# A change to a kernel

A Trainium2 kernel in raw Bass. Each change is traced through the code before it is run; then its result is given, and at the end why.

## The inputs

From the reference program:

~~~python
D_MODEL = 1024
BATCH = 1
SEQ = 256
DEPTH = 1
DA_HEADS = 4
DA_HEAD_DIM = 64
DA_WIDTH = DA_HEADS * 2 * DA_HEAD_DIM
SB_HEADS = 8
SB_HEAD_DIM = 64
SB_WIDTH = SB_HEADS * SB_HEAD_DIM
ROPE_THETA = 10000.0
Q_BLOCK = 128
IN_SIZES = (DA_WIDTH, DA_WIDTH, DA_WIDTH, SB_WIDTH, SB_WIDTH, SB_WIDTH, D_MODEL, D_MODEL)
IN_WIDTH = 3 * DA_WIDTH + 3 * SB_WIDTH + 2 * D_MODEL
N_EXPERTS = 32
TOP_K = 4
D_FF = D_MODEL
SWIGLU_LIMIT = 7.0
SWIGLU_ALPHA = 1.702
MOE_BLOCK = 256
NORM_EPS = 1e-5
kernel_name = "hybrid_diffattn_stickbreak_moe"
_drawn_inputs = setup_inputs
def setup_inputs(seed: int = 0) -> dict:
    key = jax.random.key(seed)
    ks = jax.random.split(key, 24)
    f32 = jnp.float32
    L, D, E, F = DEPTH, D_MODEL, N_EXPERTS, D_FF
    def nrm(k, shape, scale):
        return jax.random.normal(k, shape, f32) * scale
    return {
        "x": nrm(ks[0], (BATCH, SEQ, D), 1.0),
        "norm_mix_g": 1.0 + nrm(ks[1], (L, D), 0.01),
        "w_in": nrm(ks[2], (L, D, IN_WIDTH), D ** -0.5),
        "lambda_q1": nrm(ks[3], (L, DA_HEAD_DIM), 0.1),
        "lambda_k1": nrm(ks[4], (L, DA_HEAD_DIM), 0.1),
        "lambda_q2": nrm(ks[5], (L, DA_HEAD_DIM), 0.1),
        "lambda_k2": nrm(ks[6], (L, DA_HEAD_DIM), 0.1),
        "da_subln_g": 1.0 + nrm(ks[7], (L, 2 * DA_HEAD_DIM), 0.01),
        "w_da_out": nrm(ks[8], (L, DA_WIDTH, D), DA_WIDTH ** -0.5),
        "w_sb_out": nrm(ks[9], (L, SB_WIDTH, D), SB_WIDTH ** -0.5),
        "w_o": nrm(ks[10], (L, D, D), D ** -0.5),
        "norm_ffn_g": 1.0 + nrm(ks[11], (L, D), 0.01),
        "w_router": nrm(ks[12], (L, D, E), D ** -0.5),
        "b_router": nrm(ks[13], (L, E), 0.01),
        "w_gate": nrm(ks[14], (L, E, D, F), D ** -0.5),
        "b_gate": nrm(ks[15], (L, E, F), 0.01),
        "w_up": nrm(ks[16], (L, E, D, F), D ** -0.5),
        "b_up": nrm(ks[17], (L, E, F), 0.01),
        "w_down": nrm(ks[18], (L, E, F, D), F ** -0.5),
        "b_down": nrm(ks[19], (L, E, D), 0.01),
        "norm_final_g": 1.0 + nrm(ks[20], (D,), 0.01),
    }
def setup_inputs(seed=0):
    import zlib
    import numpy as np
    out = dict(_drawn_inputs(seed))
    spreads = {}
    factors = {'lambda_q2': 25.781,
     'da_subln_g': 3.667,
     'b_gate': 21.592,
     'b_up': 31.649,
     'b_down': 51.857,
     'norm_final_g': 200.0,
     'norm_ffn_g': 3.603,
     'b_router': 2.703}
    for name, (base, spread) in spreads.items():
        noise = np.random.default_rng([zlib.crc32(name.encode()), seed]).standard_normal(out[name].shape)
        drawn = base * np.exp(spread * noise) if base else spread * noise
        out[name] = __import__('jax').numpy.asarray(drawn.astype(out[name].dtype))
    for name, factor in factors.items():
        out[name] = (out[name] * factor).astype(out[name].dtype)
    return out
~~~

## The kernel

This version passes the check below. Parts that the changes do not touch are left out, as marked.

~~~python
from contextlib import ExitStack
import numpy as np
import concourse.bass as bass
import concourse.mybir as mybir
from concourse.alu_op_type import AluOpType as ALU
F32 = mybir.dt.float32
BF16 = mybir.dt.bfloat16
I32 = mybir.dt.int32
ACT = mybir.ActivationFunctionType
AX = mybir.AxisListType
P = 128
T = 256
NT = T // P
D = 1024
KC = D // P
HD = 64
HEADS = 8
DA_HEADS = 4
W512 = 512
E = 32
FF = 1024
TOP_K = 4
SLOTS = T // 4
ROUNDS = T // SLOTS
PAIRS = E // 2
PAIRS_PER_ITER = 2
ITERS = PAIRS // PAIRS_PER_ITER
SLOTS_AT_ALL = 12
SLOT_COLS = 4096
HEAD_RING = 8
HEAD_LOADS = 14
# ... lines 32 to 37 stand in the diff
LAMBDA_INIT = 0.2
LIMIT = 7.0
# ... lines 40 to 43 left out
C_ID, C_ROPE, C_IOTA, C_TRI, C_ONE, C_MDA, C_MSB, C_KEEP = 0, 128, 640, 704, 832, 960, 1216, 1344
# ... lines 45 to 64 left out
    def __init__(self, engine, semaphore, base=0):
        self.engine, self.semaphore, self.base, self.n = engine, semaphore, base, 0
    def step(self, instruction):
        instruction.then_inc(self.semaphore, 1)
        self.n += 1
    def settle(self):
        self.engine.wait_ge(self.semaphore, self.base + self.n)
QB, KB, VB, QA, KA, VA, GA0, GA1, GB0, GB1 = range(10)
STEP_OF_SLOT = [QB, KB, VB, QA, KA, VA, GA0, GA1, GB0, GB1]
STEP_SLOT = {QB: 0, KB: 1, VB: 2, QA: 3, KA: 4, VA: 5, GA0: 6, GA1: 7, GB0: 8, GB1: 9}
STEP_COLS = {QA: 0, KA: 512, VA: 1024, QB: 1536, KB: 2048, VB: 2560, GA0: 3072, GA1: 3584, GB0: 4096, GB1: 4608}
DVE_STEPS_PER_ITER = 4
SC_PER_PAIR = 4
SC_AHEAD = SC_PER_PAIR - 1
# ... lines 79 to 85 stand in the diff
        def sb(name, cols, dt=F32):
            return ctx.enter_context(nc.sbuf_tensor(name, [P, cols], dt))
        def sem(name):
            return ctx.enter_context(nc.semaphore(name))
        ring = sb("ring", SLOTS_AT_ALL * SLOT_COLS)
        def whole(s):
            at = SLOT_OF.index(s)
            return ring[:, at * SLOT_COLS:(at + 1) * SLOT_COLS]
# ... lines 94 to 98 left out
        xT_r = sb("xT", D)
        g_r = sb("g", D)
        r_va = sb("region_va", D)
        def carve(region, start, cols):
            return region[:, start:start + cols]
        r_kv = carve(whole(8), 0, 2048)
# ... lines 105 to 107 left out
        r_w = carve(whole(9), 0, 3072)
        r_wt = carve(whole(9), 3072, 768)
        r_qa = carve(whole(10), 0, 2048)
        r_ka = carve(whole(10), 2048, 1024)
        r_o = carve(whole(10), 3072, 1024)
        r_a1 = carve(whole(11), 0, 2048)
        r_a2 = carve(whole(11), 2048, 2048)
        r_ob = xT_r[:, :]
        r_tb = g_r[:, :]
        ident = sb("ident", P)[:, :]
        iota = sb("iota", SLOTS)[:, :]
# ... lines 119 to 121 left out
        g_ffn = sb("g_ffn", KC)
        g_sub = sb("g_sub", 1)
        br = sb("br", E)
# ... lines 125 to 135 stand in the diff
        mixT = hT
        g_s = o_s = g_r[:, :]
        u_s = sg_s = r_va[:, :]
        qbT = r_a2[:, 0:1024].rearrange("p (c t) -> p c t", c=4)
        sga = r_a2[:, :].rearrange("p (c t) -> p c t", c=KC)
        hTr = [r[:, :].rearrange("p (c t) -> p c t", c=KC) for r in (xT_r, g_r)]
        xT = xT_r[:, :].rearrange("p (c s) -> p c s", c=KC)
# ... lines 143 to 165 left out
        ssq, table_junk, std, rstd = (small[:, 2 * k:2 * k + 2] for k in range(4))
# ... lines 167 to 172 left out
        c2 = small[:, 80:88].rearrange("p (h a) -> p h a", a=2)
        ossq, orstd = small[:, 88:96], small[:, 96:104]
# ... lines 175 to 180 stand in the diff
        gx = sb("gx", NT * E)[:, :].rearrange("p (a n) -> p a n", a=NT)
        rkx = sb("rkx", NT * NEXT)[:, :].rearrange("p (a n) -> p a n", a=NT)
        sel_r, gs_r, gT_r = sb("sel", NT * P), sb("gs", NT * P), sb("g_T", NT * P)
        s_sel = sel_r[:, :].rearrange("p (a s) -> p a s", a=NT)
# ... lines 185 to 196 left out
        sq_junk = r_va[:, 0:W512].bitcast(BF16)
        ones_row = sb("ones_row", E)[:, :]
        ps = ctx.enter_context(nc.psum_tensor("ps", [P, 8 * W512], F32))
        def bank(b, n=1):
            return ps[:, b * W512:(b + n) * W512]
        def pair_bank(q):
            return 2 * (q % 2)
# ... lines 204 to 211 stand in the diff
        ld_lam, ld_gsub, ld_router = sem("ld_lam"), sem("ld_gsub"), sem("ld_router")
        ld_bd4, ld_gfin, ld_bias, ld_bias3 = sem("ld_bd4"), sem("ld_gfin"), sem("ld_bias"), sem("ld_bias3")
        ld_gffn = sem("ld_gffn")
        stored = sem("stored")
# ... lines 216 to 218 left out
        squared, summed, sum_spread, rooted, hg_ready, h_ready = (sem(n) for n in (
            "squared", "summed", "sum_spread", "rooted", "hg_ready", "h_ready"))
        lam_dot, lam_exp = sem("lam_dot"), sem("lam_exp")
        step_done = sem("step_done")
# ... lines 223 to 230 left out
        yb_done, ya_done, mix_ready, wo_done, x1 = (sem(n) for n in ("yb_done", "ya_done", "mix_ready", "wo_done", "x1"))
        tx_done, hTr_dve, hTr_act, rt_done = (sem(n) for n in ("tx_done", "hTr_dve", "hTr_act", "rt_done"))
        std2_ready, neg_top, bias_ready, ex_ready, mask_ready, rk_done = (sem(n) for n in (
            "std2_ready", "neg_top", "bias_ready", "ex_ready", "mask_ready", "rk_done"))
        g4_ready, g4_done, gates_T_ready, rank_moved = (sem(n) for n in (
# ... lines 236 to 242 stand in the diff
            "ht_done", "hT_ready", "down_done", "o_ready", "sc_done", "y_added"))
        fin_std, fin_done, fin_done0, fin_g, fin_bias_ready = (sem(n) for n in (
# ... lines 245 to 254 stand in the diff
                    with engine.Fori(0, ITERS) as i:
                        body(i, r * ITERS + i)
            return rounds
# ... lines 258 to 269 stand in the diff
                sp_.dma_start(iota, const_d[:, C_IOTA:C_IOTA + SLOTS]).then_inc(ld_const, 16)
                sp_.dma_start(r_w[:, 2304:2304 + C_END - C_KEEP], const_d[:, C_KEEP:C_END]).then_inc(ld_const2, 16)
                for w, b in enumerate((b_gate, b_up)):
                    sp_.dma_start(braw[:, w, :], b.rearrange("e (q n) -> (e q) n", n=BQ)).then_inc(ld_bias, 16)
# ... lines 274 to 277 left out
            def later_loads():
                sp_.dma_start(br[:, :], b_router[0].partition_broadcast(P)).then_inc(ld_router, 16)
                sp_.dma_start(wr3, w_router.rearrange("(c p) e -> p c e", c=KC)).then_inc(ld_router, 16)
                sp_.wait_ge(bias_parts, 5)
                for k in range(3):
# ... lines 283 to 307 stand in the diff
                sp_.dma_start(whole(SLOT_OF[p]), experts_v[row][:, cols]
                              ).then_inc(unit_loaded[m] if odd else slot_loaded[SLOT_OF[p]], 16)
# ... lines 310 to 318 left out
            def load_iteration(i, it, closing=False):
                for q in range(PAIRS_PER_ITER):
                    if i is None and q == 0:
                        continue
# ... lines 323 to 329 stand in the diff
                        for p in (2 * m, 2 * m + 1):
                            sp_.wait_ge(load_used, n * LOADS_PER_PAIR + p + 1)
                            if n == PAIRS - 1 and p == LOADS_PER_PAIR - 1:
                                load_last(row)
                            else:
# ... lines 335 to 341 stand in the diff
            sp_.wait_ge(rt_done, 2)
            sp_.dma_start(bd4, b_down4).then_inc(ld_bd4, 16)
            load_iteration(None, 0)
            with sp_.Fori(1, ITERS - 1) as i:
# ... lines 346 to 352 stand in the diff
                    cols = slice(half * W512, (half + 1) * W512)
                    sp_.wait_ge((fin_done0, fin_done)[a], half + 1)
                    sp_.dma_start(out_d[a * P:(a + 1) * P, cols], x3[:, a, cols]).then_inc(stored, 16)
            sp_.wait_ge(stored, 16 * 2 * NT)
# ... lines 357 to 381 left out
        def _(act):
            own = Steps(act, act_own)
            act.dma_start(ident, const_d[:, C_ID:C_ID + P]).then_inc(ld_id, 16)
            def root(a, b):
                return nc.scalar.activation(std[:, a:b], ssq[:, a:b], ACT.Sqrt, scale=1.0 / D, bias=eps)
# ... lines 387 to 397 stand in the diff
                act.wait_ge(step_done, i + 1)
            def pair_banks(i):
                return ps[:, (i % 2) * 2 * W512:((i % 2) * 2 + 2) * W512]
            wait_step(KB)
# ... lines 402 to 465 left out
            def router_input(a, b):
                act.wait_ge(tx_done, 2 * a + b + 1)
                act.wait_ge(ld_router, 16 * 2)
                act.wait_ge(ld_gffn, 16)
                for c in range(4):
                    last = nc.scalar.activation(hTr[a][:, 4 * b + c, :], bank(4 + 2 * a + b)[:, c * P:(c + 1) * P],
                                                ACT.Copy, scale=g_ffn[:, 4 * b + c:4 * b + c + 1])
                last.then_inc(hTr_act, 1)
            act.wait_ge(x1, 1)
            nc.scalar.activation(sq_junk, x3[:, 0, :], ACT.Square, accum_out=ssq[:, 0:1]).then_inc(ssq2_ready, 1)
            act.wait_ge(ssq2_ready, 1)
            root(0, 1).then_inc(std2_ready, 1)
            router_input(0, 1)
            act.wait_ge(x1, 2)
# ... lines 480 to 490 stand in the diff
                act.wait_ge(neg_top, a + 1)
                nc.scalar.activation(ex[:, a, :], lg[:, a, :], ACT.Exp, bias=rt[:, 4 + a:5 + a]).then_inc(ex_ready, 1)
            act.wait_ge(g4_done, 1)
            nc.scalar.copy(gates_T, bank(5)[:, 0:P]).then_inc(gates_T_ready, 1)
            def expert_iteration(i, it):
                for q in range(PAIRS_PER_ITER):
                    n = it * PAIRS_PER_ITER + q
                    first, second = pair_bank(q), pair_bank(q + 1)
                    act.wait_ge(g_clipped, n + 1)
                    nc.scalar.activation(sg_s, g_s, ACT.Sigmoid, scale=ALPHA).then_inc(sig_ready, 1)
                    act.wait_ge(gt_done, n + 1)
                    nc.scalar.copy(g_T, bank(first)[:, 0:T]).then_inc(gt_ready, 1)
                    for b in range(2):
                        act.wait_ge(ht_done, n * 2 + b + 1)
                        nc.scalar.copy(hTm[:, 4 * b:4 * b + 4, :],
                                       bank(second + b).rearrange("p (c s) -> p c s", c=4)).then_inc(hT_ready, 1)
                    for b in range(2):
                        if b == 0:
                            act.wait_ge(down_done, n + 1)
                        else:
                            act.wait_ge(load_used, it * LOADS_PER_ITER + LOADS_PER_PAIR * (q + 2))
                        nc.scalar.copy(o_s[:, b * W512:(b + 1) * W512], bank(first + b)).then_inc(o_ready, 1)
# ... lines 513 to 527 left out
            for half in range(2):
                cols = slice(half * W512, (half + 1) * W512)
                act.wait_ge(fin_g, half + 1)
                nc.scalar.activation(x3[:, 0, cols], xg[:, cols], ACT.Copy,
                                     scale=rstd[:, 0:1]).then_inc(fin_done0, 1)
# ... lines 533 to 545 stand in the diff
            dve.wait_ge(hg_ready, KC)
            for b in range(2):
                nc.vector.tensor_tensor(hT[:, 4 * b:4 * b + 4, :], hg[:, 4 * b:4 * b + 4, :],
                                        inv_rms.unsqueeze(1).to_broadcast([P, 4, T]), ALU.mult).then_inc(h_ready, 1)
# ... lines 550 to 562 left out
            def wait_step(i):
                dve.wait_ge(step_done, i + 1)
# ... lines 565 to 571 stand in the diff
            dve.wait_ge(const_cast, 1)
# ... lines 573 to 683 left out
            def residual(a, halves):
                dve.wait_ge(ld_x[a], 16)
                for half in halves:
                    cols = slice(half * W512, (half + 1) * W512)
                    last = nc.vector.tensor_tensor(x3[:, a, cols], bank(2 * a + half), x3[:, a, cols], ALU.add)
                last.then_inc(x1, 1)
            def router_input(a, b):
                dve.wait_ge(tx_done, 2 * a + b + 1)
                dve.wait_ge(ld_router, 16 * 2)
                dve.wait_ge(ld_gffn, 16)
                nc.vector.tensor_tensor(hTr[a][:, 4 * b:4 * b + 4, :],
# ... lines 695 to 700 stand in the diff
                own.settle()
# ... lines 702 to 726 left out
            router_input(0, 0)
            inverse_root(0)
# ... lines 729 to 739 stand in the diff
            dve.wait_ge(rk_done, 1)
            own.step(nc.vector.scalar_tensor_tensor(
                out=rkx[:, :, 0:E], in0=bank(4)[:, 0:2 * E].rearrange("p (a e) -> p a e", a=NT), scalar=1.0,
                in1=mask, op0=ALU.add, op1=ALU.mult))
            own.settle()
# ... lines 745 to 756 stand in the diff
                    nc.vector.tensor_tensor(xT[:, 4 * b:4 * b + 4, :],
                                            bank(banks + b).rearrange("p (c s) -> p c s", c=4),
                                            g_ffn[:, 4 * b:4 * b + 4].unsqueeze(2).to_broadcast([P, 4, P]),
                                            ALU.mult).then_inc(xT_ready, 1)
# ... lines 761 to 780 left out
            own.settle()
            own.step(nc.vector.tensor_reduce(rt[:, 11:12], nrd, AX.X, ALU.add))
# ... lines 783 to 789 stand in the diff
                    pair = i * PAIRS_PER_ITER + q
                    first, second = pair_bank(q), pair_bank(q + 1)
                    dve.wait_ge(load_used, it * LOADS_PER_ITER + LOADS_PER_PAIR * (q + 1) + 4)
# ... lines 793 to 803 left out
                    dve.wait_ge(load_used, it * LOADS_PER_ITER + LOADS_PER_PAIR * (q + 1) + 8)
                    steps.step(nc.vector.tensor_scalar(u_s, bank(second, 2), LIMIT, -LIMIT, ALU.min, ALU.max))
# ... lines 806 to 820 stand in the diff
                    dve.wait_ge(sc_done, rounds * (SC_PER_PAIR * PAIRS) + 2 * a + half)
                    nc.vector.tensor_tensor(x3[:, a, cols], bank(Y_B + 2 * a + half), x3[:, a, cols],
                                            ALU.add).then_inc(y_added, 1)
# ... lines 824 to 832 left out
            for a in range(NT):
# ... lines 834 to 838 left out
                for half in range(2):
                    cols = slice(half * W512, (half + 1) * W512)
                    nc.vector.scalar_tensor_tensor(out=x3[:, a, cols], in0=x3[:, a, cols], scalar=rstd[:, a:a + 1],
                                                   in1=gfin[:, cols], op0=ALU.mult, op1=ALU.mult).then_inc(fin_done, 1)
        @block.tensor
# ... lines 844 to 860 stand in the diff
                        for c in range(KC):
# ... lines 862 to 883 stand in the diff
                    for c, rows, z in pair:
                        mm(z[:, 0:T], kbT[rows, c, 0:P], qbT[rows, c, :], start=True, stop=True)
# ... lines 886 to 893 left out
            def stick_values(g):
                pe.wait_ge(sb_a, g + 1)
                for hh in (0, 2):
                    pair = [(j, 4 * g + j, bank(4)[j % 2 * HD:(j % 2 + 1) * HD, (j // 2) * T:(j // 2 + 1) * T])
# ... lines 898 to 900 left out
                    for j, h, o in pair:
# ... lines 902 to 908 stand in the diff
            stick_scores(0)
# ... lines 910 to 995 left out
            def router_transposes(a, halves):
                for b in halves:
                    for c in range(4):
# ... lines 999 to 1009 stand in the diff
                pe.wait_ge(mix_ready, j // 2 + 1)
# ... lines 1011 to 1037 stand in the diff
            pe.wait_ge(mask_ready, 2)
            mm(r[:, E:2 * E], one_b[:, :], mask_b[:, 0, :], start=True, stop=False)
# ... lines 1040 to 1042 left out
            def gather(banks, chunks):
                for c in chunks:
                    for a in range(NT):
                        last = mm(bank(banks + c // 4)[:, (c % 4) * P:(c % 4 + 1) * P], x3[:, a, c * P:(c + 1) * P],
                                  s_sel[:, a, :], start=a == 0, stop=a == NT - 1)
                    if c % 4 == 3:
                        last.then_inc(gat_done, 1)
                return last
# ... lines 1051 to 1062 left out
            def expert_iteration(i, it, opening=False, closing=False):
                for q in range(PAIRS_PER_ITER):
                    n = it * PAIRS_PER_ITER + q
                    first_pair, last_pair = opening and q == 0, closing and q == PAIRS_PER_ITER - 1
# ... lines 1067 to 1075 stand in the diff
                            pe.wait_ge(unit_loaded[m // 2], (n + 1) * 16)
                        return whole(s).rearrange("p (c k n) -> p c k n", k=2, c=2)
# ... lines 1078 to 1100 left out
                    def transpose_gates():
                        pe.wait_ge(gs_ready, n + 1)
# ... lines 1103 to 1116 stand in the diff
                        for c in range(4 * b, 4 * b + 4):
# ... lines 1118 to 1124 stand in the diff
                            rows = slice(k * SLOTS, (k + 1) * SLOTS)
                            last = mm(bank(first + half)[rows, :], hTm[:, 2 * m + c, rows],
# ... lines 1127 to 1160 left out
            expert_iteration(0, 0, opening=True)
# ... lines 1162 to 1168 stand in the diff
def by_partition(w, cols):
    return np.ascontiguousarray(w[:, cols].reshape(-1, P, cols.stop - cols.start).transpose(1, 0, 2)).reshape(P, -1)
def head_weights(a):
    out = np.empty((HEAD_LOADS, P, SLOT_COLS), np.float32)
    for n, step in enumerate(STEP_OF_SLOT):
# ... lines 1174 to 1190 stand in the diff
        out[:, w] = a[name].reshape(PAIRS, 2, 2, 4, P, D).transpose(0, 2, 4, 3, 1, 5)
    return out.reshape(PAIRS * UNITS * P, 2 * SLOT_COLS)
def kernel(**inputs):
# ... lines 1194 to 1199 left out
    def give(name, array):
        array = np.ascontiguousarray(array)
# ... lines 1202 to 1208 stand in the diff
    give("w_router", a["w_router"])
# ... lines 1210 to 1222 left out
~~~

## The check

Each version is built for the chip and then run in the instruction-level simulator with its race detector on. The run must end, and the outputs must be finite and agree with the reference within bounds. A version can fail by a data race, a semaphore race, a deadlock, NaN or inf, wrong values, a read of memory that it has not written, or a refusal by the build. The simulator fills memory that was never written with NaN and refuses most reads of bytes that still belong to an earlier tile. The race detector takes semaphore waits and drains, with what follows from them, as order. Queue order serves between TensorE's matmuls and transposes, except in the row-tile case below; on another engine it does not order a compute instruction's write after an earlier compute instruction's read, whatever the distance. It also counts as data races, when nothing orders them, two engines on one PSUM bank and 32-partition quadrant, reads included; two matmuls from different row tiles of one tiling mode into one bank and quadrant; and two Pool instructions in which different Q7 cores both read or both write the same 16 partitions, the cores being counted from each operand's start partition. A wait on an engine's compute instruction covers its earlier compute instructions. Most reads of SBUF or PSUM bytes last written under another tensor's name are refused, padding included.

## Change 1, to the kernel above

~~~diff
--- before.py
+++ after.py
@@ -32,6 +32,7 @@
 LOADS_PER_PAIR = 12
 LOADS_PER_ITER = PAIRS_PER_ITER * LOADS_PER_PAIR
 ROWS2 = 2 * D
+FIRST_COLS = T + W512
 NEXT = E + 2
 BQ = FF // (P // E)
 NORM_EPS = 1e-5
@@ -79,7 +80,7 @@
 SLOT_OF = [6, 7, 0, 8, 1, 9, 2, 3, 10, 4, 5, 11]
 assert sorted(SLOT_OF) == list(range(SLOTS_AT_ALL))
 UNITS = LOADS_PER_PAIR // 2
-def build(nc, x_d, xT_d, lam_q1, lam_k1, lam_q2, lam_k2, subln_g, norm_ffn_g, w_router, b_router, b_gate, b_up,
+def build(nc, x_d, first_d, lam_q1, lam_k1, lam_q2, lam_k2, subln_g, norm_ffn_g, w_router, b_router, b_gate, b_up,
           b_down4, norm_final_g, head_d, experts_d, const_d, out_d):
     ctx = ExitStack()
     with ctx:
@@ -125,11 +126,16 @@
         bias3 = sb("bias3", 2 * D, BF16)[:, :].rearrange("p (w n) -> p w n", w=2)
         small = sb("small", 112)
         x3 = x_t[:, :].rearrange("p (a n) -> p a n", a=NT)
-        g_mix = carve(whole(10), 0, KC)
-        x_in = carve(whole(10), KC, 2048).rearrange("p (c t) -> p c t", c=KC)
-        ones = carve(r_ka, 512, P)
-        squares = r_a2[:, :]
-        sums, roots = carve(r_kv, 0, T), carve(r_kv, T, T)
+        assert SLOT_OF.index(4) == SLOT_OF.index(10) + 1
+        first = ring[:, SLOT_OF.index(10) * SLOT_COLS:SLOT_OF.index(10) * SLOT_COLS + KC + KC * FIRST_COLS]
+        g_mix = first[:, 0:KC]
+        first_c = first[:, KC:KC + KC * FIRST_COLS].rearrange("p (c n) -> p c n", c=KC)
+        x_in, w_first = first_c[:, :, 0:T], first_c[:, :, T:FIRST_COLS]
+        ones = carve(r_w, 2624, P)
+        squares = r_a2[:, :].rearrange("p (c t) -> p c t", c=KC)
+        pair_sums = [carve(r_kv, b * W512, W512) for b in range(2)]
+        sums = [carve(r_kv, 2 * W512 + b * T, T) for b in range(2)]
+        roots = carve(r_kv, 3 * W512, T)
         inv_rms = carve(r_wt, 512, T)
         hg = r_w[:, 0:2048].rearrange("p (c t) -> p c t", c=KC)
         hT = r_a1[:, :].rearrange("p (c t) -> p c t", c=KC)
@@ -175,6 +181,7 @@
         nrd = small[:, 104:108]
         eps = small[:, 108:109]
         ssq_half, root_bias = small[:, 109:110], small[:, 110:111]
+        ssq_third = small[:, 111:112]
         fin_ssq, fin_bias = ossq[:, 0:4], ossq[:, 4:6]
         fin_junk = r_va[:, :].bitcast(BF16)
         nr_i = sb("nr_i", 1, I32)
@@ -204,8 +211,7 @@
         Y_B = 4
         slot_loaded = [sem(f"slot_loaded{s}") for s in range(SLOTS_AT_ALL)]
         unit_loaded = [sem(f"unit_loaded{m}") for m in range(UNITS)]
-        first_cols, last_rows = [sem(f"first_cols{j}") for j in range(2)], sem("last_rows")
-        ld_xT = [sem(f"ld_xT{b}") for b in range(2)]
+        ld_first, last_rows = [sem(f"ld_first{c}") for c in range(KC)], sem("last_rows")
         load_used = sem("load_used")
         ld_x = [sem(f"ld_x{a}") for a in range(NT)]
         ld_id, ld_const, ld_const2 = sem("ld_id"), sem("ld_const"), sem("ld_const2")
@@ -236,7 +242,7 @@
             "g4_ready", "g4_done", "gates_T_ready", "rank_moved"))
         bias_parts, nr_ready, ssq1_ready, ssq2_ready = (sem(n) for n in (
             "bias_parts", "nr_ready", "ssq1_ready", "ssq2_ready"))
-        sel_ready, gat_done, xT_ready = (sem(n) for n in ("sel_ready", "gat_done", "xT_ready"))
+        sel_ready, oh_ready, gat_done, xT_ready = (sem(n) for n in ("sel_ready", "oh_ready", "gat_done", "xT_ready"))
         g_clipped, gs_ready, gt_done, gt_ready, sig_ready, act_ready = (sem(n) for n in (
             "g_clipped", "gs_ready", "gt_done", "gt_ready", "sig_ready", "act_ready"))
         ht_done, hT_ready, down_done, o_ready, sc_done, y_added = (sem(n) for n in (
@@ -245,10 +251,12 @@
             "fin_std", "fin_done", "fin_done0", "fin_g", "fin_bias_ready"))
         head_v = head_d.rearrange("(u p) n -> u p n", p=P)
         experts_v = experts_d.rearrange("(u p) n -> u p n", p=P)
-        def rounds_after_first(engine, body, before=None):
+        def rounds_after_first(engine, body, before=None, resume=None):
             engine.wait_ge(nr_ready, 1)
             rounds = engine.value_load(nr_i[0:1, 0:1], min_val=1, max_val=ROUNDS)
             with engine.If(rounds > 1):
+                if resume:
+                    resume()
                 with engine.Fori(1, rounds) as r:
                     if before:
                         before(r)
@@ -258,12 +266,11 @@
         block = ctx.enter_context(nc.Block())
         @block.sync
         def _(sp_):
-            def load_x_part(b):
-                lo, hi = (0, KC + 4 * T) if b == 0 else (KC + 4 * T, KC + KC * T)
-                sp_.dma_start(whole(10)[:, lo:hi], xT_d[:, lo:hi]).then_inc(ld_xT[b], 16)
-            def load_first(lo, hi, loaded):
-                cols = slice(lo * KC * P, hi * KC * P)
-                sp_.dma_start(whole(0)[:, cols], head_v[0][:, cols]).then_inc(loaded, 16)
+            def load_first():
+                for c in range(KC):
+                    lo = KC + c * FIRST_COLS if c else 0
+                    hi = KC + (c + 1) * FIRST_COLS
+                    sp_.dma_start(first[:, lo:hi], first_d[:, lo:hi]).then_inc(ld_first[c], 16)
             def small_loads():
                 sp_.dma_start(cst2, const_d[:, C_TRI:C_KEEP]).then_inc(ld_const, 16)
                 sp_.dma_start(rope_t, const_d[:, C_ROPE:C_ROPE + 2 * T]).then_inc(ld_const, 16)
@@ -283,25 +290,20 @@
                     for q in range(P // E):
                         sp_.dma_start(bias3[k * E:(k + 1) * E, :, q * BQ:(q + 1) * BQ],
                                       bpart[k][q:P:P // E, :, :]).then_inc(ld_bias3, 16)
-            for n in range(HEAD_LOADS):
+            load_first()
+            for n in (1, 2, 3, 5, 6, 7, 8, 4, *range(9, HEAD_LOADS)):
                 if n == 2:
                     small_loads()
-                if n == HEAD_RING:
-                    later_loads()
-                s = n % HEAD_RING
-                if n >= HEAD_RING:
-                    sp_.wait_ge(step_done, STEP_OF_SLOT[n - HEAD_RING] + 1)
-                if n == 5:
+                if n == 7:
                     for a in range(NT):
                         sp_.dma_start(x3[:, a, :], x_d[a * P:(a + 1) * P, :]).then_inc(ld_x[a], 16)
-                if n == 0:
-                    load_x_part(0)
-                    load_first(0, 1, first_cols[0])
-                    load_x_part(1)
-                    load_first(1, 2, first_cols[1])
-                    load_first(2, 4, slot_loaded[0])
-                else:
-                    sp_.dma_start(whole(s), head_v[n]).then_inc(slot_loaded[s], 16)
+                if n == 4:
+                    sp_.wait_ge(step_done, QB + 1)
+                if n == HEAD_RING + 1:
+                    later_loads()
+                if n > HEAD_RING:
+                    sp_.wait_ge(step_done, STEP_OF_SLOT[n - HEAD_RING] + 1)
+                sp_.dma_start(whole(n % HEAD_RING), head_v[n - 1]).then_inc(slot_loaded[n % HEAD_RING], 16)
             def load_half(row, p):
                 m, odd = divmod(p, 2)
                 cols = slice(odd * SLOT_COLS, (odd + 1) * SLOT_COLS)
@@ -323,7 +325,7 @@
                     n = it * PAIRS_PER_ITER + q
                     for m in range(UNITS):
                         row = ((0 if i is None else i) * PAIRS_PER_ITER + q) * UNITS + m
-                        if not closing:
+                        if not (closing or i is None):
                             sp_.wait_ge(load_used, n * LOADS_PER_PAIR + 2 * m + 2)
                             load_unit(row, m)
                             continue
@@ -335,7 +337,7 @@
                                 load_half(row, p)
             slot_free = {6: (step_done, GA0 + 1), 7: (step_done, GA1 + 1), 8: (da_read, HEADS), 9: (tro, 1),
                          0: (step_done, GB0 + 1), 1: (step_done, GB1 + 1), 2: (yb_done, 4), 3: (ya_done, 4),
-                         10: (mix_ready, 4), 4: (wo_done, 2), 5: (wo_done, 3), 11: (wo_done, 3)}
+                         10: (mix_ready, 4), 4: (wo_done, 2), 5: (wo_done, 4), 11: (wo_done, 4)}
             for p in range(LOADS_PER_PAIR):
                 sp_.wait_ge(*slot_free[SLOT_OF[p]])
                 load_half(p // 2, p)
@@ -346,7 +348,7 @@
                 load_iteration(i, i)
             load_iteration(ITERS - 1, ITERS - 1, closing=True)
             rounds = rounds_after_first(sp_, load_iteration)
-            sp_.wait_ge(gat_done, rounds * (2 * PAIRS) + 2)
+            sp_.wait_ge(ht_done, rounds * (2 * PAIRS))
             sp_.dma_start(gfin, norm_final_g.partition_broadcast(P)).then_inc(ld_gfin, 16)
             for a in range(NT):
                 for half in range(2):
@@ -387,11 +389,12 @@
             act.wait_ge(zeroed, 1)
             nc.scalar.activation(table_junk, ones_row[:, 0:2], ACT.Sqrt)
             for b in range(2):
-                act.wait_ge(ld_xT[b], 16)
-                nc.scalar.activation(squares[:, b * 4 * T:(b + 1) * 4 * T],
-                                     x_in[:, 4 * b:4 * b + 4, :], ACT.Square).then_inc(squared, 1)
+                for c in range(4 * b, 4 * b + 4):
+                    act.wait_ge(ld_first[c], 16)
+                nc.scalar.activation(squares[:, 4 * b:4 * b + 4, :], x_in[:, 4 * b:4 * b + 4, :],
+                                     ACT.Square).then_inc(squared, 1)
             act.wait_ge(sum_spread, 1)
-            nc.scalar.activation(roots, bank(4)[:, 0:T], ACT.Sqrt, scale=1.0 / D, bias=eps).then_inc(rooted, 1)
+            nc.scalar.activation(roots, bank(0)[:, 0:T], ACT.Sqrt, scale=1.0 / D, bias=eps).then_inc(rooted, 1)
             act.wait_ge(lam_dot, 2)
             nc.scalar.activation(lam4[:, 2:4], lam4[:, 0:2], ACT.Exp).then_inc(lam_exp, 1)
             def wait_step(i):
@@ -480,11 +483,13 @@
             nc.scalar.activation(sq_junk[:, 0:W512], x3[:, 1, 0:W512], ACT.Square,
                                  accum_out=ssq_half).then_inc(ssq2_ready, 1)
             router_input(1, 0)
-            act.wait_ge(x1, 3)
             act.wait_ge(ssq2_ready, 2)
-            nc.scalar.activation(sq_junk[:, 0:W512], x3[:, 1, W512:D], ACT.Square,
-                                 accum_out=ssq[:, 1:2]).then_inc(ssq2_ready, 1)
-            act.wait_ge(ssq2_ready, 3)
+            for k, total in enumerate((ssq_third, ssq[:, 1:2])):
+                act.wait_ge(x1, 3 + k)
+                act.wait_ge(ssq2_ready, 2 + k)
+                nc.scalar.activation(sq_junk[:, 0:T], x3[:, 1, W512 + k * T:W512 + (k + 1) * T], ACT.Square,
+                                     accum_out=total).then_inc(ssq2_ready, 1)
+            act.wait_ge(ssq2_ready, 4)
             act.wait_ge(bias_ready, 1)
             nc.scalar.activation(std[:, 1:2], ssq[:, 1:2], ACT.Sqrt, scale=1.0 / D, bias=root_bias).then_inc(std2_ready, 1)
             for a in range(NT):
@@ -533,13 +538,18 @@
         @block.vector
         def _(dve):
             own = Steps(dve, dve_own)
-            for c in range(KC):
-                if c % 4 == 0:
-                    dve.wait_ge(ld_xT[c // 4], 16)
-                nc.vector.tensor_scalar(hg[:, c, :], x_in[:, c, :], g_mix[:, c:c + 1], None,
-                                        ALU.mult).then_inc(hg_ready, 1)
-            dve.wait_ge(squared, 2)
-            nc.vector.tensor_reduce(sums, squares.rearrange("p (c t) -> p t c", c=KC), AX.X, ALU.add).then_inc(summed, 1)
+            for b in range(2):
+                for c in range(4 * b, 4 * b + 4):
+                    dve.wait_ge(ld_first[c], 16)
+                    nc.vector.tensor_scalar(hg[:, c, :], x_in[:, c, :], g_mix[:, c:c + 1], None,
+                                            ALU.mult).then_inc(hg_ready, 1)
+                dve.wait_ge(squared, b + 1)
+                own.step(nc.vector.tensor_tensor(pair_sums[b].rearrange("p (c t) -> p c t", c=2),
+                                                 squares[:, 4 * b:4 * b + 2, :], squares[:, 4 * b + 2:4 * b + 4, :],
+                                                 ALU.add))
+                own.settle()
+                nc.vector.tensor_tensor(sums[b], pair_sums[b][:, 0:T], pair_sums[b][:, T:2 * T],
+                                        ALU.add).then_inc(summed, 1)
             dve.wait_ge(rooted, 1)
             own.step(nc.vector.reciprocal(inv_rms, roots))
             own.settle()
@@ -565,7 +575,7 @@
             def pair_banks(i):
                 return ps[:, (i % 2) * 2 * W512:((i % 2) * 2 + 2) * W512]
             wait_step(QB)
-            nc.vector.scalar_tensor_tensor(out=qbT, in0=pair_banks(QB).rearrange("p (c t) -> p c t", c=4),
+            nc.vector.scalar_tensor_tensor(out=qbT, in0=bank(4, 4).rearrange("p (j n) -> p j n", j=4)[:, :, 0:T],
                                            scalar=Q_SCALE, in1=inv_rms.unsqueeze(1).to_broadcast([P, 4, T]),
                                            op0=ALU.mult, op1=ALU.mult).then_inc(evac[QB], 1)
             dve.wait_ge(ld_const, 16 * 3)
@@ -695,6 +705,18 @@
                                         bank(4 + 2 * a + b).rearrange("p (c t) -> p c t", c=4),
                                         g_ffn[:, 4 * b:4 * b + 4].unsqueeze(2).to_broadcast([P, 4, P]),
                                         ALU.mult).then_inc(hTr_dve, 1)
+            def router_input_quarter(k):
+                c = 4 + 2 * k
+                dve.wait_ge(tx_done, 4 + k)
+                nc.vector.tensor_tensor(hTr[1][:, c:c + 2, :],
+                                        bank(7)[:, 2 * k * P:2 * (k + 1) * P].rearrange("p (c t) -> p c t", c=2),
+                                        g_ffn[:, c:c + 2].unsqueeze(2).to_broadcast([P, 2, P]),
+                                        ALU.mult).then_inc(hTr_dve, 1)
+            def residual_quarter(k):
+                dve.wait_ge(wo_done, 3 + k)
+                cols = slice(W512 + k * T, W512 + (k + 1) * T)
+                nc.vector.tensor_tensor(x3[:, 1, cols], bank(3)[:, k * T:(k + 1) * T], x3[:, 1, cols],
+                                        ALU.add).then_inc(x1, 1)
             def inverse_root(a):
                 dve.wait_ge(std2_ready, a + 1)
                 own.step(nc.vector.reciprocal(rstd[:, a:a + 1], std[:, a:a + 1]))
@@ -729,11 +751,15 @@
             dve.wait_ge(wo_done, 2)
             residual(1, (0,))
             choose(0)
-            dve.wait_ge(ssq2_ready, 2)
-            nc.vector.tensor_scalar(root_bias, ssq_half, 1.0 / D, NORM_EPS, ALU.mult, ALU.add).then_inc(bias_ready, 1)
-            dve.wait_ge(wo_done, 3)
-            residual(1, (1,))
-            router_input(1, 1)
+            residual_quarter(0)
+            router_input_quarter(0)
+            dve.wait_ge(ssq2_ready, 3)
+            own.step(nc.vector.tensor_tensor(root_bias, ssq_half, ssq_third, ALU.add))
+            own.settle()
+            own.step(nc.vector.tensor_scalar(root_bias, root_bias, 1.0 / D, NORM_EPS, ALU.mult, ALU.add))
+            nc.vector.engine_nop().then_inc(bias_ready, 1)
+            residual_quarter(1)
+            router_input_quarter(1)
             inverse_root(1)
             choose(1)
             own.settle()
@@ -745,12 +771,14 @@
             def select(q, pair):
                 for k in range(2):
                     for a in range(NT):
-                        nc.vector.tensor_scalar(s_sel[:, a, k * SLOTS:(k + 1) * SLOTS], iota,
-                                                rkx[:, a, bass.ds(pair * 2 + k, 1)], rstd[:, a:a + 1], ALU.is_equal,
-                                                ALU.mult)
+                        last = nc.vector.tensor_scalar(s_sel[:, a, k * SLOTS:(k + 1) * SLOTS], iota,
+                                                       rkx[:, a, bass.ds(pair * 2 + k, 1)], rstd[:, a:a + 1],
+                                                       ALU.is_equal, ALU.mult)
+                last.then_inc(sel_ready, 1)
+                for k in range(2):
                     last = nc.vector.tensor_copy(oh[q][0:3 * E, k * SLOTS:(k + 1) * SLOTS],
                                                  e3_b[0:3 * E, bass.ds(pair * 2 + k, 1)].to_broadcast([3 * E, SLOTS]))
-                last.then_inc(sel_ready, 1)
+                last.then_inc(oh_ready, 1)
             def gathered(n_value, banks):
                 for b in range(2):
                     dve.wait_ge(gat_done, n_value * 2 - 1 + b)
@@ -783,7 +811,7 @@
             own.settle()
             nc.vector.tensor_copy(nr_i[:, :], rt[:, 11:12]).then_inc(nr_ready, 1)
             base = own.n
-            def expert_iteration(i, it):
+            def expert_iteration(i, it, closing=False):
                 steps = Steps(dve, dve_own, it * DVE_STEPS_PER_ITER + base)
                 for q in range(PAIRS_PER_ITER):
                     n = it * PAIRS_PER_ITER + q
@@ -806,15 +834,18 @@
                     steps.settle()
                     nc.vector.scalar_tensor_tensor(out=g_s, in0=u_s, scalar=1.0, in1=g_s, op0=ALU.add,
                                                    op1=ALU.mult).then_inc(act_ready, 1)
-                    gathered(n + 2, first)
+                    if not (closing and q == PAIRS_PER_ITER - 1):
+                        gathered(n + 2, first)
                 assert steps.n == DVE_STEPS_PER_ITER
-            with dve.Fori(0, ITERS) as i:
+            with dve.Fori(0, ITERS - 1) as i:
                 expert_iteration(i, i)
+            expert_iteration(ITERS - 1, ITERS - 1, closing=True)
             def next_round(r):
                 nc.vector.tensor_scalar(rkx, rkx, -float(SLOTS), None, ALU.add).then_inc(rank_moved, 1)
                 dve.wait_ge(rank_moved, r)
                 nc.vector.tensor_scalar(rt[:, 12:13], rkx[:, 0, 0:1], 0.0, None, ALU.mult)
-            rounds = rounds_after_first(dve, expert_iteration, next_round)
+            rounds = rounds_after_first(dve, expert_iteration, next_round,
+                                        resume=lambda: gathered(PAIRS + 1, pair_bank(1)))
             def add_experts(a):
                 for half in range(2):
                     cols = slice(half * W512, (half + 1) * W512)
@@ -844,17 +875,13 @@
         def _(pe):
             mm = nc.tensor.matmul
             def wait_slot(n):
-                pe.wait_ge(slot_loaded[n % HEAD_RING], 16 * (n // HEAD_RING + 1))
+                pe.wait_ge(slot_loaded[n % HEAD_RING], 16 * (n // HEAD_RING + (1 if n % HEAD_RING else 0)))
             def project(i, halfway=None):
                 n = STEP_SLOT[i]
-                if n:
-                    wait_slot(n)
-                if i == KB:
-                    pe.wait_ge(h_ready, 2)
+                wait_slot(n)
                 if i >= 2:
                     pe.wait_ge(evac[i - 2], 1)
                 w = slot(n % HEAD_RING, KC, W512)
-                w0 = whole(0).rearrange("p (j c n) -> p j c n", j=4, c=KC)
                 b = (i % 2) * 2
                 if i in (VB, VA):
                     for a in range(NT):
@@ -862,22 +889,30 @@
                             last = mm(bank(b + a), hT[:, c, a * P:(a + 1) * P], w[:, c, :], start=c == 0, stop=c == KC - 1)
                 else:
                     for j in range(4):
-                        if i == QB and j < 3:
-                            pe.wait_ge((*first_cols, slot_loaded[0])[j], 16)
                         if halfway and j == 2:
                             halfway()
                         for c in range(KC):
-                            if i == QB and j == 0:
-                                pe.wait_ge(hg_ready, c + 1)
-                            wj = w0[:, j, c, :] if i == QB else w[:, c, j * P:(j + 1) * P]
-                            h = hg[:, c, :] if i == QB else hT[:, c, :]
+                            if i == KB and j == 0 and c % 4 == 0:
+                                pe.wait_ge(h_ready, c // 4 + 1)
+                            wj, h = w[:, c, j * P:(j + 1) * P], hT[:, c, :]
                             last = mm(bank(b + j // 2)[:, (j % 2) * T:(j % 2 + 1) * T], wj, h, start=c == 0,
                                       stop=c == KC - 1)
                 last.then_inc(step_done, 1)
             def spread_sum():
-                pe.wait_ge(summed, 1)
                 pe.wait_ge(zeroed, 1)
-                mm(bank(4)[:, 0:T], ones, sums, start=True, stop=True).then_inc(sum_spread, 1)
+                for b in range(2):
+                    pe.wait_ge(summed, b + 1)
+                    last = mm(bank(0)[:, 0:T], ones, sums[b], start=b == 0, stop=b == 1)
+                last.then_inc(sum_spread, 1)
+            def project_first():
+                for c in range(KC):
+                    if c == KC - 2:
+                        spread_sum()
+                    pe.wait_ge(hg_ready, c + 1)
+                    for j in range(4):
+                        last = mm(bank(4 + j)[:, 0:T], w_first[:, c, j * P:(j + 1) * P], hg[:, c, :], start=c == 0,
+                                  stop=c == KC - 1)
+                last.then_inc(step_done, 1)
             def stick_scores(g):
                 for hh in (0, 2):
                     pair = [(2 * g + hh // 2, slice(j * HD, (j + 1) * HD), bank(4 + hh + j)) for j in range(2)]
@@ -902,7 +937,7 @@
                         last = mm(o[:, P:T], vb3[:, 1, h * HD:(h + 1) * HD], zb[:, j, T:BLOCKS], start=False,
                                   stop=True)
                 last.then_inc(sb_o, 1)
-            project(QB, halfway=spread_sum)
+            project_first()
             project(KB)
             project(VB)
             pe.wait_ge(evac[KB], 1)
@@ -999,11 +1034,17 @@
                         lo = (4 * b + c) * P
                         last = nc.tensor.transpose(bank(4 + 2 * a + b)[:, c * P:(c + 1) * P], x3[:, a, lo:lo + P], ident)
                     last.then_inc(tx_done, 1)
-            def router_logits(a, halves):
-                for c in (4 * b + c for b in halves for c in range(4)):
+            def router_logits(a, chunks):
+                for c in chunks:
                     last = mm(bank(a)[:, 0:E], hTr[a][:, c, :], wr3[:, c, :], start=c == 0, stop=c == KC - 1)
-                if 1 in halves:
+                if chunks[-1] == KC - 1:
                     last.then_inc(rt_done, 1)
+            def router_transposes_quarter(k):
+                pe.wait_ge(x1, 3 + k)
+                for c in (2 * k, 2 * k + 1):
+                    last = nc.tensor.transpose(bank(7)[:, c * P:(c + 1) * P], x3[:, 1, W512 + c * P:W512 + (c + 1) * P],
+                                               ident)
+                last.then_inc(tx_done, 1)
             def out_weights(j, half):
                 return slot((12 + half) % HEAD_RING, KC, W512)[:, j, :]
             for j in range(KC):
@@ -1011,27 +1052,38 @@
                 for half in range(2):
                     last = mm(bank(half), mixT[:, j, 0:P], out_weights(j, half), start=j == 0, stop=j == KC - 1)
             last.then_inc(wo_done, 1)
-            for half in range(2):
-                for j in range(KC):
-                    last = mm(bank(2 + half), mixT[:, j, P:T], out_weights(j, half), start=j == 0, stop=j == KC - 1)
-                    if (half, j) == (0, 2):
-                        pe.wait_ge(x1, 1)
-                        router_transposes(0, (0, 1))
-                    if (half, j) == (0, 6):
-                        pe.wait_ge(hTr_dve, 1)
-                        pe.wait_ge(hTr_act, 1)
-                        router_logits(0, (0, 1))
-                    if (half, j) == (1, 1):
-                        pe.wait_ge(x1, 2)
-                        router_transposes(1, (0,))
-                    if (half, j) == (1, 5):
-                        pe.wait_ge(hTr_act, 2)
-                        router_logits(1, (0,))
-                last.then_inc(wo_done, 1)
-            pe.wait_ge(x1, 3)
-            router_transposes(1, (1,))
-            pe.wait_ge(hTr_dve, 2)
-            router_logits(1, (1,))
+            def second_tokens(j, half, lo, hi):
+                return mm(bank(2 + half)[:, lo:hi], mixT[:, j, P:T], out_weights(j, half)[:, lo:hi], start=j == 0,
+                          stop=j == KC - 1)
+            for j in range(KC):
+                last = second_tokens(j, 0, 0, W512)
+                if j == 2:
+                    pe.wait_ge(x1, 1)
+                    router_transposes(0, (0, 1))
+                if j == 6:
+                    pe.wait_ge(hTr_dve, 1)
+                    pe.wait_ge(hTr_act, 1)
+                    router_logits(0, range(KC))
+            last.then_inc(wo_done, 1)
+            for j in range(KC):
+                last = second_tokens(j, 1, 0, T)
+                if j == 3:
+                    pe.wait_ge(x1, 2)
+                    router_transposes(1, (0,))
+            last.then_inc(wo_done, 1)
+            for j in range(KC):
+                last = second_tokens(j, 1, T, W512)
+                if j == 3:
+                    router_transposes_quarter(0)
+                    pe.wait_ge(hTr_act, 2)
+                    router_logits(1, range(4))
+                if j == 6:
+                    pe.wait_ge(hTr_dve, 2)
+                    router_logits(1, range(4, 6))
+            last.then_inc(wo_done, 1)
+            router_transposes_quarter(1)
+            pe.wait_ge(hTr_dve, 3)
+            router_logits(1, range(6, KC))
             r = bank(4)
             pe.wait_ge(mask_ready, 1)
             mm(r[:, 0:E], su_b[:, :], mask_b[:, 0, :], start=True, stop=True).then_inc(load_used, LOADS_PER_PAIR)
@@ -1067,9 +1119,9 @@
                     first, second = pair_bank(q), pair_bank(q + 1)
                     def loaded(m):
                         s = SLOT_OF[m]
-                        if m % 2 == 0 and (first_pair or closing):
-                            before = len(range(s, HEAD_LOADS, HEAD_RING)) if s < HEAD_RING else 0
-                            pe.wait_ge(slot_loaded[s], (before + (1 if first_pair else 2 + q)) * 16)
+                        if m % 2 == 0 and (opening or closing):
+                            before = len(range(s or HEAD_RING, HEAD_LOADS, HEAD_RING)) if s < HEAD_RING else 0
+                            pe.wait_ge(slot_loaded[s], (before + (1 if opening else 3) + q) * 16)
                         elif last_pair and m == LOADS_PER_PAIR - 1:
                             pe.wait_ge(last_rows, 16)
                         else:
@@ -1103,14 +1155,14 @@
                         for a in range(NT):
                             last = nc.tensor.transpose(bank(first)[:, a * P:(a + 1) * P], gs[:, a, :], ident)
                         last.then_inc(gt_done, 1)
-                    pe.wait_ge(sel_ready, n + 1)
+                    pe.wait_ge(oh_ready, n + 1)
                     def gather_next():
                         pe.wait_ge(sel_ready, n + 2)
                         gather(first, range(KC))
                     gate_or_up(0, first)
                     gate_or_up(1, second)
                     pe.wait_ge(gt_ready, n + 1)
-                    if q == 1:
+                    if q == 1 and not last_pair:
                         gather_next()
                     pe.wait_ge(act_ready, n + 1)
                     for b in range(2):
@@ -1118,7 +1170,7 @@
                             last = nc.tensor.transpose(bank(second + b)[:, (c % 4) * P:(c % 4 + 1) * P],
                                                        g_s[:, c * P:(c + 1) * P], ident)
                         last.then_inc(ht_done, 1)
-                    if q == 1:
+                    if q == 1 and not last_pair:
                         pe.wait_ge(xT_ready, n * 2 + 4)
                     def down(w, m, half, c):
                         for k in range(2):
@@ -1162,7 +1214,10 @@
             with pe.Fori(1, ITERS - 1) as i:
                 expert_iteration(i, i)
             expert_iteration(ITERS - 1, ITERS - 1, closing=True)
-            rounds_after_first(pe, expert_iteration)
+            def gather_again():
+                pe.wait_ge(sel_ready, PAIRS + 1)
+                gather(pair_bank(1), range(KC))
+            rounds_after_first(pe, expert_iteration, resume=gather_again)
 def rotary_columns():
     return np.arange(W512).reshape(2, 4, 2, HD // 2).transpose(0, 2, 1, 3).reshape(W512)
 _PLAIN = ["lambda_q1", "lambda_k1", "lambda_q2", "lambda_k2", "da_subln_g"]
@@ -1174,17 +1229,18 @@
         c0 = STEP_COLS[step]
         if step in (QA, KA):
             out[n] = by_partition(a["w_in"][:, c0 + rotary_columns()], slice(0, W512))
-        elif step == QB:
-            for j in range(4):
-                cols = slice(c0 + j * P, c0 + (j + 1) * P)
-                out[n][:, j * KC * P:(j + 1) * KC * P] = by_partition(a["w_in"], cols)
-        else:
+        elif step != QB:
             out[n] = by_partition(a["w_in"], slice(c0, c0 + W512))
     out[10] = by_partition(a["w_sb_out"], slice(0, D))
     out[11] = by_partition(a["w_da_out"], slice(0, D))
     for half in range(2):
         out[12 + half] = by_partition(a["w_o"], slice(half * W512, (half + 1) * W512))
-    return out.reshape(HEAD_LOADS * P, SLOT_COLS)
+    return out[1:].reshape((HEAD_LOADS - 1) * P, SLOT_COLS)
+def first_operands(a):
+    x_cols = by_partition(a["x"].reshape(T, D).T, slice(0, T)).reshape(P, KC, T)
+    w_cols = by_partition(a["w_in"], slice(STEP_COLS[QB], STEP_COLS[QB] + W512)).reshape(P, KC, W512)
+    gains = a["norm_mix_g"].reshape(KC, P).T
+    return np.concatenate([gains, np.concatenate([x_cols, w_cols], 2).reshape(P, KC * FIRST_COLS)], 1)
 def expert_weights(a):
     out = np.empty((PAIRS, 3, 2, P, 4, 2, D), np.float32)
     for w, name in enumerate(("w_gate", "w_up", "w_down")):
@@ -1202,7 +1258,7 @@
         arrays[f"in_{name}"] = array
         args.append(nc.dram_tensor(f"in_{name}", array.shape, mybir.dt.from_np(array.dtype), kind="ExternalInput").ap())
     give("x", a["x"])
-    give("xT", np.concatenate([a["norm_mix_g"].reshape(KC, P).T, by_partition(a["x"].reshape(T, D).T, slice(0, T))], 1))
+    give("first", first_operands(a))
     for name in _PLAIN:
         give(name, a[name][None])
     give("norm_ffn_g", a["norm_ffn_g"].reshape(KC, P).T)
~~~

### Trace

1. Hunks in order.
- `FIRST_COLS` = 768; `first_d` replaces `xT_d`.
- `first` spans ring positions 8 and 9 (slots 10 and 4); `ones`, `pair_sums`, `sums`, `roots` move; `ssq_third` = `small[:, 111:112]`.
- New semaphores `ld_first[0..7]` and `oh_ready`; `resume` hook inside `If(rounds > 1)`.
- SP: eight first loads, new head order, `head_v[n - 1]`, half loads in the opening iteration, `wo_done` 4, `gfin` behind `ht_done`.
- ACT: per-chunk waits, `roots` from bank 0, two quarter Squares.
- DVE: two-stage sums, `qbT` from banks 4–7, `router_input_quarter` (bank 7), `residual_quarter` (bank 3), `root_bias` chain with `engine_nop`, split `select`, closing iteration.
- PE: `wait_slot`, `project_first`, `spread_sum` into bank 0, `second_tokens` in three groups, `loaded` counts, skipped last gather.
- Host: `first_operands`, `out[1:]`.

2. Layout of `first`. `SLOT_OF.index(10)` = 8 and `SLOT_OF.index(4)` = 9, so the assert holds. The length is 8 + 8·768 = 6152, which is 2056 columns into slot 4. `load_first` writes [0,776), [776,1544) and so on up to 6152, without gaps. The load of slot 4 waits `step_done >= QB + 1`, the last matmul of `project_first`. That matmul waited `hg_ready` 8, and `spread_sum` waited `summed` 2, which follows `squared` 2. All PE, DVE and ACT reads of `first` therefore precede the overwrite.

3. Scratch regions. `ones` takes `r_w[2624:2752]`, clear of `hg` [0,2048). The constant load into `r_w` starts at 2304 with length `C_END - C_KEEP`; `C_END` is left out. The memset of `ones` is also left out. In `r_kv`, `pair_sums` take 0–1024, `sums` 1024–1536 and `roots` 1536–1792 of 2048: disjoint. `own.settle()` orders `pair_sums[b]` before its read.

4. Early PSUM. Each QB group j has bank 4+j to itself, so each `start=c == 0` clears only its own bank. `spread_sum` opens and closes bank 0 between c=5 and c=6. Does `project(KB)` meet ACT reading bank 0? KB uses b = 2, banks 2 and 3. VB writes bank 0 after `evac[QB]`, which follows `rooted` through the DVE wait. `stick_scores(0)` writes banks 4–7 after VB's wait on `evac[QB]`, so DVE's read of `bank(4, 4)` is finished.

5. Slot counts. Slot 0 is now loaded only at n=8: `wait_slot(8)` gives 16·(1+0) = 16. `wait_slot(12)` on slot 4 gives 32 from loads n=4 and n=12. In `loaded`, slot 0 has `before = len(range(8, 14, 8))` = 1. Even halves are loaded for opening q=0, opening q=1, closing q=0 and closing q=1, so the counts are before+1, +2, +3, +4, matching `(1 if opening else 3) + q`. The odd halves still add 16 per pair to `unit_loaded`.

6. `wo_done` now has four increments: after the first tokens (1), after bank 2 (2), after `bank(3)[:, 0:T]` (3), after `bank(3)[:, T:W512]` (4). `residual_quarter(0)` does `dve.wait_ge(wo_done, 3 + k)` with k=0 and reads `bank(3)[:, 0:256]` on all 128 partitions.

7. What does PE do after increment 3? The next loop starts with `second_tokens(0, 1, T, W512)`, a matmul into `bank(3)[:, 256:512]`, also on 128 partitions. `second_tokens` holds no wait. j = 0, 1, 2, 3 are issued directly after the matmul that carries `then_inc(wo_done, 1)`. The first wait in that loop is `pe.wait_ge(x1, 3 + k)` in `router_transposes_quarter(0)`, after the j=3 matmul.

8. Is the DVE read ordered against those four matmuls? DVE waits only for `wo_done` 3, which covers PE up to the end of the first quarter. Its next wait on PE that could cover the later matmuls is `tx_done` 4, which comes after the read. PE learns of the read only through `x1` = 3, after j=3. So the read of bank 3 and the writes j=0..3 into bank 3 have no order in either direction. The columns differ, but the Trainium skill's page "PSUM — Partial Sum Buffer" says that two engines on one bank and quadrant collide even at different addresses, and the check counts this as a data race. Matmuls j=4..7 follow the wait on `x1` 3 and are ordered. The conflict stands on every schedule, since no semaphore connects the pair.

9. Values in bank 3. `start=j == 0` of the second quarter clears the written-bits of the whole bank but not the data, and the first quarter's group is complete. The values are sound; the fault is the collision alone.

10. Bank 7. `router_transposes_quarter(0)` writes columns 0–256 and raises `tx_done` to 4 (earlier increments: a=0 twice, a=1 b=0 once). DVE reads them, raising `hTr_dve` to 2. PE waits `hTr_dve` 2 at j=6 before `router_transposes_quarter(1)` writes columns 256–512, so that write follows the read. ACT's `router_input(1, 0)` reads bank 6, a different bank.

11. Bank 1. `router_logits(1, range(4))`, `range(4, 6)` and `range(6, KC)` form one group with `start` at c=0; no other group opens in bank 1 between them. `chunks[-1] == KC - 1` holds once per a, giving `rt_done` = 2. The residual read of bank 1 for a=0 is covered by `x1` 1.

12. Deadlock in the tail? PE at j=3 waits `x1` 3, which needs `choose(0)` (left out) and `wo_done` 3, already raised. DVE waits `ssq2_ready` 3, which ACT gives after `x1` 3. `residual_quarter(1)` needs `wo_done` 4, which needs `hTr_dve` 2 and `hTr_act` 2, both given earlier. No cycle shows.

13. `root_bias`. The `tensor_scalar` that writes it increments `dve_own`; `bias_ready` rides on `nc.vector.engine_nop()` with no `own.settle()` between them. The Trainium skill's page "VectorE: DVE Perf Modes" says an `ENGINE_NOP` reaches the engine, and the check states that a wait on an engine's compute instruction covers its earlier compute instructions. ACT's read is then covered. Whether the builder offers `engine_nop` under that name is not printed. In the run this place comes after step 8. The `sq_junk` writes are chained by `ssq2_ready` 2, 3.

14. Expert loop. The last gather is skipped on both PE and DVE in the closing pair and restored by `resume` at `pair_bank(1)`; `gathered(PAIRS + 1, ...)` waits `gat_done` 33 and 34. `oh_ready` at n+1 also covers the earlier `s_sel` writes of the same `select`. `ht_done` reaches 2·PAIRS per round, meeting SP's wait; where `gfin` lies is left out. Whether DVE still runs `select` for pair PAIRS is in omitted lines.

15. Weighing. The head section closes on its printed waits, with `ones` resting on unseen lines. The first fault that the printed lines show is the unordered DVE read of bank 3 against PE's first four matmuls of the last quarter, certain on every schedule. The later places are only possible faults and in the run come after it. The forecast is a data race by PSUM bank conflict on bank 3.

Verdict before the run: it fails with a data race (chance of passing: 4 in 100).

### Result

The version failed with a data race.

~~~text
PsumBankConflict: PSUM bank conflict (core 0): DVE READ(ps) and the earlier PE WRITE(ps) both use PSUM bank 3, partitions 0-31, and nothing orders them: the earlier instruction is PE instruction #522 and engine DVE is only synchronized with PE instructions through #518.
Prior Instruction I-2307 :  PE Matmult out=[dt.float32@ps_set+1792:[[4096, 128], [1, 256]]] in=[dt.float32@ring_set+42752:[[49152, 128], [1, 256]], dt.float32@ring_set+45952:[[49152, 128], [1, 128]]] start_tensor_calc=False stop_tensor_calc=False tile_size=(128, 128) tile_position=(0, 0) 
Current Instruction I-1119 : DVE TensorTensor wait:S[wo_done]>=3 out=[dt.float32@x_set+1536:[[2048, 128], [1, 256]]] in=[dt.float32@ps_set+1536:[[4096, 128], [1, 256]], dt.float32@x_set+1536:[[2048, 128], [1, 256]]] op=AluOpType.add  update:S[x1]++1
~~~

## Trying a fix

Steps 6 to 8 found this: I-1119, waiting `wo_done` 3, reads bank 3 unordered against the last quarter's matmuls, here I-2307, PE #522, beyond #518. That quarter needs its own bank; bank 5, freed by `hTr_act` 1, spares PE another wait.

~~~diff
--- before.py
+++ after.py
@@ -716,5 +716,5 @@
                 dve.wait_ge(wo_done, 3 + k)
                 cols = slice(W512 + k * T, W512 + (k + 1) * T)
-                nc.vector.tensor_tensor(x3[:, 1, cols], bank(3)[:, k * T:(k + 1) * T], x3[:, 1, cols],
+                nc.vector.tensor_tensor(x3[:, 1, cols], bank(3 + 2 * k)[:, k * T:(k + 1) * T], x3[:, 1, cols],
                                         ALU.add).then_inc(x1, 1)
             def inverse_root(a):
@@ -1054,5 +1054,5 @@
             last.then_inc(wo_done, 1)
             def second_tokens(j, half, lo, hi):
-                return mm(bank(2 + half)[:, lo:hi], mixT[:, j, P:T], out_weights(j, half)[:, lo:hi], start=j == 0,
+                return mm(bank(5 if lo else 2 + half)[:, lo:hi], mixT[:, j, P:T], out_weights(j, half)[:, lo:hi], start=j == 0,
                           stop=j == KC - 1)
             for j in range(KC):
~~~

PE now fills bank 5 while DVE reads bank 3. ACT's earlier reads of bank 5 precede PE's wait on `hTr_act` 1. DVE reads bank 5 after `wo_done` 4 and before `hTr_dve` 3, which PE awaits before any later use. No count changes. The risk left is a second fault, such as `engine_nop` or a left-out line around `select` or `gfin`; a pass is likely. Chance of passing: 85 in 100.

The patched version passed the check.

The run confirms that giving the last quarter bank 5 removes the conflict; the patched version was not run on a chip. It cures the fault, since the two engines now work in different banks. It gives up no overlap and no part of the change, and adds no wait. The last quarter borrows a bank that `router_transposes(0, (0, 1))` had used. A bank of its own was a choice and not a need: a PE wait on `x1` 3 before the last quarter's first matmul would also order the pair, though the four matmuls would then no longer run beside the read. The printed lines show no other place to mend.

## Why change 1 failed

The deciding rule is the check's and that of the Trainium skill's page "PSUM — Partial Sum Buffer": two engines on one bank and quadrant collide even at disjoint columns. Before the change bank 3 was read only after `wo_done` 3 had closed the whole bank. By that page a chip would raise `PSUM_COLLISION` and mostly return wrong reads when the accesses overlap (not run).

The trace in hindsight. The trace's verdict was right. Steps 7 and 8 decided it: no wait in `second_tokens`, the first wait on `x1` 3 only after j=3, and the bank-and-quadrant rule applied despite disjoint columns. Steps 3, 12, 13 and 14 rested in part on unseen things: the memset of `ones` and `C_END`, `choose(0)`, the availability of `engine_nop`, the place of `gfin` and the last `select`. The patched version changes only the bank lines and keeps all of these, so those doubts close for the simulator's check on the paths it ran, not for the chip. Whether the `If(rounds > 1)` path with `resume`, which needs that last `select`, was taken is not shown. Step 1 lists `pair_sums` among what moves, but the change adds it; nothing rests on that. The trace named no second certain fault, and none showed once the first was gone.

To carry over. When a matmul output is split into column pieces so that DVE or ACT can read an early piece, check which bank PE writes between the increment that releases the reader and PE's next wait on that reader; if it is the same bank and quadrant, disjoint columns give no protection.
